# A change to a kernel

A Trainium2 kernel in Tile. Each change is traced through the code before it is run; then its result is given, and at the end why.

## The reference

~~~python
import jax, jax.numpy as jnp
from jax import lax
import numpy as np
D_MODEL = 1024
BATCH = 1
SEQ = 1024
DEPTH = 1
CHUNK = 64
RET_HEADS = 4
RET_QK_DIM = 256
RET_V_DIM = 256
RET_QK = RET_HEADS * RET_QK_DIM
RET_V = RET_HEADS * RET_V_DIM
POOL_WINDOWS = (2, 4, 8, 16)
POOL_GROUPS = 4
POOL_GROUP_DIM = 256
POOL_WIDTH = POOL_GROUPS * POOL_GROUP_DIM
N_BRANCH = 2
IN_WIDTH = 2 * RET_QK + 2 * RET_V + POOL_WIDTH + N_BRANCH * D_MODEL
D_FF = 2816
ROPE_BASE = 10000.0
NORM_EPS = 1e-6
FFN_RES_WEIGHT = 0.5
kernel_name = "hybrid_retention_pool_macaron"
def rmsnorm(x, g):
    xf = x.astype(jnp.float32)
    y = xf * lax.rsqrt(jnp.mean(xf * xf, axis=-1, keepdims=True) + NORM_EPS)
    return (y * g.astype(jnp.float32)).astype(x.dtype)
def swiglu_ffn(x, w_in, w_out):
    gate, up = jnp.split(x @ w_in, 2, axis=-1)
    return (jax.nn.silu(gate) * up) @ w_out
def rotary(x):
    s, d = x.shape[1], x.shape[-1]
    half = d // 2
    inv_freq = ROPE_BASE ** (-jnp.arange(half, dtype=jnp.float32) / half)
    ang = jnp.arange(s, dtype=jnp.float32)[:, None] * inv_freq[None, :]
    cos = jnp.cos(ang)[None, :, None, :].astype(x.dtype)
    sin = jnp.sin(ang)[None, :, None, :].astype(x.dtype)
    x1, x2 = x[..., :half], x[..., half:]
    return jnp.concatenate([x1 * cos - x2 * sin, x1 * sin + x2 * cos], axis=-1)
def retention(q, k, v):
    b, s, h, dk = q.shape
    dv = v.shape[-1]
    nc = s // CHUNK
    log_gamma = jnp.log(1.0 - 2.0 ** (-5.0 - jnp.arange(h, dtype=jnp.float32)))
    idx = jnp.arange(CHUNK, dtype=jnp.float32)
    inner_decay = jnp.exp(log_gamma[:, None, None] * jnp.abs(idx[:, None] - idx[None, :]))
    q_decay = jnp.exp(log_gamma[None, :] * (idx[:, None] + 1.0))
    k_decay = jnp.exp(log_gamma[None, :] * (CHUNK - 1.0 - idx[:, None]))
    chunk_decay = jnp.exp(log_gamma * CHUNK)
    qc = q.reshape(b, nc, CHUNK, h, dk)
    kc = k.reshape(b, nc, CHUNK, h, dk)
    vc = v.reshape(b, nc, CHUNK, h, dv)
    scores = jnp.einsum("bnchd,bnshd->bnhcs", qc, kc) * inner_decay[None, None]
    inner = jnp.einsum("bnhcs,bnshe->bnche", scores, vc)
    def step(state, inp):
        q_i, k_i, v_i = inp
        cross = jnp.einsum("bchd,bhde->bche", q_i * q_decay[None, :, :, None], state)
        new_state = state * chunk_decay[None, :, None, None] + jnp.einsum(
            "bchd,bche->bhde", k_i * k_decay[None, :, :, None], v_i)
        return new_state, cross
    state0 = jnp.zeros((b, h, dk, dv), jnp.float32)
    xs = (qc.transpose(1, 0, 2, 3, 4), kc.transpose(1, 0, 2, 3, 4), vc.transpose(1, 0, 2, 3, 4))
    _, cross = lax.scan(step, state0, xs)
    out = inner + cross.transpose(1, 0, 2, 3, 4)
    return out.reshape(b, s, h, dv)
def multiscale_pool(p, w_group, scale):
    b, s, _ = p.shape
    pf = p.astype(jnp.float32).reshape(b, s, POOL_GROUPS, POOL_GROUP_DIM)
    cs = jnp.concatenate([jnp.zeros((b, 1, POOL_GROUPS, POOL_GROUP_DIM), jnp.float32),
                          jnp.cumsum(pf, axis=1)], axis=1)
    t = jnp.arange(s, dtype=jnp.float32)
    outs = []
    for g, w in enumerate(POOL_WINDOWS):
        cs_g = cs[:, :, g]
        shifted = jnp.pad(cs_g[:, : s + 1 - w], ((0, 0), (w - 1, 0), (0, 0)))
        count = jnp.minimum(t + 1.0, float(w))[None, :, None]
        outs.append((cs_g[:, 1:] - shifted) / count - pf[:, :, g])
    pooled = jnp.stack(outs, axis=2)
    mixed = jnp.einsum("bsgc,gcd->bsgd", pooled, w_group.astype(jnp.float32))
    return (mixed.reshape(b, s, POOL_WIDTH) * scale.astype(jnp.float32)).astype(p.dtype)
def setup_inputs(seed: int = 0) -> dict:
    key = jax.random.key(seed)
    ks = jax.random.split(key, 20)
    f32 = jnp.float32
    def nrm(k, shape, fan_in):
        return jax.random.normal(k, shape, f32) * (fan_in ** -0.5)
    def gain(k, shape):
        return 1.0 + 0.02 * jax.random.normal(k, shape, f32)
    return {
        "x": jax.random.normal(ks[0], (BATCH, SEQ, D_MODEL), f32),
        "norm_ffn1": gain(ks[1], (DEPTH, D_MODEL)),
        "ffn1_w_in": nrm(ks[2], (DEPTH, D_MODEL, 2 * D_FF), D_MODEL),
        "ffn1_w_out": nrm(ks[3], (DEPTH, D_FF, D_MODEL), D_FF),
        "norm_mix": gain(ks[4], (DEPTH, D_MODEL)),
        "w_in": nrm(ks[5], (DEPTH, D_MODEL, IN_WIDTH), D_MODEL),
        "gate_bias": 0.02 * jax.random.normal(ks[6], (DEPTH, N_BRANCH, D_MODEL), f32),
        "pool_w": nrm(ks[7], (DEPTH, POOL_GROUPS, POOL_GROUP_DIM, POOL_GROUP_DIM), POOL_GROUP_DIM),
        "pool_scale": gain(ks[8], (DEPTH, POOL_WIDTH)),
        "w_ret_up": nrm(ks[9], (DEPTH, RET_V, D_MODEL), RET_V),
        "w_pool_up": nrm(ks[10], (DEPTH, POOL_WIDTH, D_MODEL), POOL_WIDTH),
        "w_out": nrm(ks[11], (DEPTH, D_MODEL, D_MODEL), D_MODEL),
        "norm_ffn2": gain(ks[12], (DEPTH, D_MODEL)),
        "ffn2_w_in": nrm(ks[13], (DEPTH, D_MODEL, 2 * D_FF), D_MODEL),
        "ffn2_w_out": nrm(ks[14], (DEPTH, D_FF, D_MODEL), D_FF),
        "norm_final": gain(ks[15], (D_MODEL,)),
    }
def reference(x, norm_ffn1, ffn1_w_in, ffn1_w_out, norm_mix, w_in, gate_bias, pool_w,
              pool_scale, w_ret_up, w_pool_up, w_out, norm_ffn2, ffn2_w_in, ffn2_w_out,
              norm_final):
    b, s, _ = x.shape
    split_points = [RET_QK, 2 * RET_QK, 2 * RET_QK + RET_V, 2 * RET_QK + 2 * RET_V,
                    2 * RET_QK + 2 * RET_V + POOL_WIDTH]
    h = x
    for l in range(DEPTH):
        h = h + FFN_RES_WEIGHT * swiglu_ffn(rmsnorm(h, norm_ffn1[l]), ffn1_w_in[l], ffn1_w_out[l])
        u = rmsnorm(h, norm_mix[l])
        proj = u @ w_in[l]
        q, k, v, g_ret, p, gates = jnp.split(proj, split_points, axis=-1)
        q = rotary(q.reshape(b, s, RET_HEADS, RET_QK_DIM))
        k = rotary(k.reshape(b, s, RET_HEADS, RET_QK_DIM)) * (RET_QK_DIM ** -0.5)
        v = v.reshape(b, s, RET_HEADS, RET_V_DIM)
        ret = retention(q.astype(jnp.float32), k.astype(jnp.float32), v.astype(jnp.float32))
        ret = ret * lax.rsqrt(jnp.mean(ret * ret, axis=-1, keepdims=True) + NORM_EPS)
        ret = ret.reshape(b, s, RET_V).astype(proj.dtype) * jax.nn.silu(g_ret)
        pool_out = multiscale_pool(p, pool_w[l], pool_scale[l])
        gate = jax.nn.sigmoid(gates.reshape(b, s, N_BRANCH, D_MODEL) + gate_bias[l])
        merged = gate[:, :, 0] * (ret @ w_ret_up[l]) + gate[:, :, 1] * (pool_out @ w_pool_up[l])
        h = h + merged @ w_out[l]
        h = h + FFN_RES_WEIGHT * swiglu_ffn(rmsnorm(h, norm_ffn2[l]), ffn2_w_in[l], ffn2_w_out[l])
    return rmsnorm(h, norm_final)
_drawn_inputs = setup_inputs
def setup_inputs(seed=0):
    import zlib
    import numpy as np
    out = dict(_drawn_inputs(seed))
    spreads = {}
    factors = {'norm_ffn1': 5.562,
     'norm_mix': 3.919,
     'gate_bias': 8.0,
     'pool_scale': 20.9,
     'norm_ffn2': 21.38,
     'norm_final': 8.187}
    for name, (base, spread) in spreads.items():
        noise = np.random.default_rng([zlib.crc32(name.encode()), seed]).standard_normal(out[name].shape)
        drawn = base * np.exp(spread * noise) if base else spread * noise
        out[name] = __import__('jax').numpy.asarray(drawn.astype(out[name].dtype))
    for name, factor in factors.items():
        out[name] = (out[name] * factor).astype(out[name].dtype)
    return out
~~~

## The kernel

This version passes the check below. Parts that the changes do not touch are left out, as marked.

~~~python
from collections import deque
from contextlib import ExitStack, nullcontext
from itertools import chain
import numpy as np
import concourse.bass as bass
from concourse import mybir
from concourse._compat import with_exitstack
F32 = mybir.dt.float32
F32R = mybir.dt.float32r
BF16 = mybir.dt.bfloat16
AF = mybir.ActivationFunctionType
ALU = mybir.AluOpType
ADD, SUB, MUL = ALU.add, ALU.subtract, ALU.mult
P = 128
S = 1024
D = 1024
KT = D // P
H = S // 2
# ... lines 19 to 25 left out
V_FFN1, V_MIX, V_FFN2, V_FINAL, V_SCALE, V_B0, V_B1, V_ONE = (i * KT for i in range(8))
# ... lines 27 to 36 left out
class Flow:
    def __init__(self):
        self.back, self.rate = deque(), 2
    def run(self, steps):
        ahead = deque()
        for step in chain(steps, [None] * LOOK):
# ... lines 43 to 45 left out
            if len(ahead) > LOOK:
                done = ahead.popleft()
# ... lines 48 to 54 left out
    def until(self, ready):
        while not ready():
            self.back.popleft()()
    def add(self, *work):
        self.back.extend(work)
@with_exitstack
def block_kernel(ctx: ExitStack, tc, x, x_tok, vecs, f1_in, f1_out, w_in, w_v, pool_w, w_ret, w_pool, w_o,
# ... lines 62 to 64 left out
    tt = nc.vector.tensor_tensor
    stt = nc.vector.scalar_tensor_tensor
    act = nc.scalar.activation
    copy = nc.scalar.copy
    soon = tc.high_priority
    flow = Flow()
# ... lines 71 to 73 left out
    dr = ctx.enter_context(tc.tile_pool(name="dr", bufs=1, space=bass.MemoryType.DRAM))
# ... lines 75 to 77 left out
        return sb.tile([P, 2, H], F32R, tag="tl", bufs=N_TL, name=name)
    def wt(name):
        return sb.tile([P, 2, 8, P], F32R, tag="wt", bufs=N_WT, name=name)
    def raw(name):
        return sb.tile([P, S], F32, tag="raw", bufs=N_RAW, name=name)
    def tl(name):
        return sb.tile([P, S], F32, tag="tl", bufs=N_TL, name=name)
    def t4(name):
        return sb.tile([P, S], F32, tag="t4", bufs=N_T4, name=name)
# ... lines 87 to 92 left out
    def load(dst, src):
        nc.sync.dma_start(dst, src)
    def spill(name, n, width=S):
        return [dr.tile([P, width], F32, tag=f"{name}{i}", name=f"{name}{i}") for i in range(n)]
    def half(t, j):
        return t[:, j * H : (j + 1) * H]
# ... lines 99 to 104 left out
        act(hi, src, AF.Copy, scale=by)
        stt(lo, src, by, hi.bitcast(F32), MUL, SUB)
    def operand(src, name):
        m = mv(name)
        split(m[:, 0], m[:, 1], src)
        return m
    def weights(src, name):
        w = wt(name)
        n = src.shape[-1] // P
        split(flat(w, 0, n), flat(w, 1, n), src)
        return w
    def mm3(dst, w, m, start, stop):
        mm(dst, w[0], m[0], start=start, stop=False, skip_group_check=True)
        mm(dst, w[0], m[1], start=False, stop=False, skip_group_check=True)
        mm(dst, w[1], m[0], start=False, stop=stop, skip_group_check=True)
# ... lines 120 to 195 left out
    class Next(Norm):
        def __init__(self, name, gain, keep=None, within=2):
# ... lines 198 to 202 left out
        def quarter(self, mt, tokens, src):
            self.tiles[mt, tokens.start // H] = src
            if self.keep is not None:
                load(self.keep[mt][:, tokens], src)
            self.square(mt, tokens, src)
        def put(self, n, i, src, by=None):
            m = mv(f"{self.name}{n}{i}")
            if by is None:
                split(m[:, 0], m[:, 1], src)
            else:
                split_scaled(m[:, 0], m[:, 1], src, by)
            self.M[n, i] = m
        def g(self, mt, v=None):
            v = vec if v is None else v
            return v[:, self.gain + mt : self.gain + mt + 1]
        def r11(self, i):
            self.put("R11", i, self.tiles[i, 0], self.g(i))
        def r12(self, i):
            self.put("R12", i, self.tiles[i, 1], self.g(i))
        def r22(self, i):
            R22 = self.tiles[i + 4, 1]
            act(R22, R22, AF.Copy, scale=self.g(i + 4))
        def t2(self, i):
            R11, R12, R22 = self.tiles[i, 0], self.tiles[i, 1], self.tiles[i + 4, 1]
            t1 = self.t1s[i] = c2(f"{self.name}t1{i}")
            tt(t1, R12, R11, SUB)
            stt(R11, t1, self.g(i, neg), R22, MUL, ADD)
            self.put("T2", i, R11)
        def t1(self, i):
            self.put("T1", i, self.t1s.pop(i), self.g(i))
        def t3(self, i):
            R12, R22 = self.tiles[i, 1], self.tiles[i + 4, 1]
            stt(R12, R12, self.g(i, neg), R22, MUL, ADD)
            self.put("T3", i, R12)
        def r21(self, i):
            self.put("R21", i, self.tiles[i + 4, 0], self.g(i + 4))
        def p22(self, i):
            self.put("R22", i, self.tiles[i + 4, 1])
        def inner(self, n):
            near, far = slice(0, HD), slice(HD, H)
            R = [self.M["R22", i] for i in range(4)]
            at = {"x11": (0, near), "x12": (0, far), "x21": (2, near), "x22": (2, far), "t3": (0, far)}
            form = lambda x: [(R[at[x][0] + z], at[x][1]) for z in range(2)]
            def less(d, a, b):
                tt(d, a[0], b[0], SUB)
                q = c2(f"{self.name}less{len(self.raws)}")[:, :HD]
                tt(q, a[1], b[1], SUB)
                tt(d, d, q, ADD)
            def less_whole(d, a, t):
                tt(d, a[0], t, SUB)
                tt(d, d, a[1], ADD)
# ... lines 254 to 260 left out
            name, make = (("t1", lambda d, z: less(d, part("x12", z), part("x11", z))),
                          ("t2", lambda d, z: less_whole(d, part("x22", z), self.raws["t1"][:, halves[z]])),
                          ("t4", lambda d, z: less_whole(d, part("x21", z), self.raws["t2"][:, halves[z]])),
                          ("t3", lambda d, z: less(d, part("x22", z), part("x12", z))))[n]
# ... lines 265 to 267 left out
            if name == "t3":
                for z, (m, sl) in enumerate(form("t3")):
                    split(*parts(m, sl), t[:, halves[z]])
                self.M["in", "t3"] = form("t3")
# ... lines 272 to 275 left out
        def t4_(self, i):
            R21, T2 = self.tiles[i + 4, 0], self.tiles[i, 0]
            stt(R21, R21, self.g(i + 4), T2, MUL, SUB)
            self.put("T4", i, R21)
        def work(self, *steps):
            for f in steps:
                for i in range(4):
                    flow.add(lambda f=f, i=i: f(i))
        def stats(self, sums=None):
            def go():
                r = inverse_root(sums if sums is not None else token_sums(self.ssq, range(8), self.name), D, self.name)
                self.r_tok = r
                rb = t4(f"{self.name}rb")
                spread_by_dma(r, self.name, rb)
                self.rb = rb
            flow.add(go)
        def operand(self, n, i):
            flow.until(lambda: (n, i) in self.M)
            return self.M[n, i]
        def rms(self):
            flow.until(lambda: self.rb is not None)
# ... lines 297 to 303 stand in the diff
        def fresh(n):
            return raw(f"{tag}{n}")[:, :width]
        def blocks():
            needs = {0: ("L11",), 1: ("L21", "L22"), 2: ("L21", "L22"), 3: ("L21", "L22"), 4: ("L12",), 5: ("L12",), 6: ("L22",)}
            for name in dict.fromkeys(name for n in order for name in needs[n]):
                t[name] = fresh(name)
                load(t[name], src[("L11", "L21", "L22", "L12").index(name)])
        def sums():
            if "S1" in t:
                return
            t["S1"] = fresh("S1")
            tt(t["S1"], t["L21"], t["L22"], ADD)
            t["S3"] = t.pop("L21")
            tt(t["S3"], t["L11"], t["S3"], SUB)
        def s2():
            if "S2" not in t:
                t["S2"] = t.pop("L11")
                tt(t["S2"], t["S1"], t["S2"], SUB)
        def s4():
            s2()
            t["S4"] = t["S2"]
# ... lines 325 to 330 stand in the diff
                    s2()
                t["w", n] = weights(t[n], f"{tag}w{n}")
            return go
        def prod(z, dst, w, m, start, stop):
            for i in range(4):
                mm3(G[z][dst], parts(t["w", w], 4 * z + i), parts(nx.operand(m, i)), start and i == 0, stop and i == 3)
        def u(z, n):
            G[z][n] = c2(f"{outs[z][0]}{n}")
            return G[z][n]
        def b1(z):
            g, name = G[z], outs[z][0]
            g["a"] = bank(f"{name}a")
            prod(z, "a", "L11", "R11", True, False)
            g["b"] = sum_bank(f"{name}b")
            with soon():
                copy(g["b"], g["a"])
        def b6(z):
            prod(z, "b", "S2", "T2", False, False)
            with soon():
                copy(u(z, "v"), G[z]["b"])
        def fourth(z):
            if "b5" in G[z] and "p7" in G[z]:
                with soon():
                    outs[z][1]((1, 1), G[z]["b"], G[z]["p7"])
        def b5(z):
            prod(z, "b", "S1", "T1", False, False)
            G[z]["b5"] = True
            fourth(z)
        def b7(z):
            G[z]["e"] = bank(f"{outs[z][0]}e")
            prod(z, "e", "S3", "T3", True, False)
            with soon():
                copy(u(z, "p7"), G[z]["e"])
            fourth(z)
        def b2(z):
            prod(z, "a", "L12", "R21", False, True)
            with soon():
                outs[z][1]((0, 0), G[z]["a"], None)
        def second(z, extra=None):
            with soon():
                outs[z][1]((0, 1), G[z]["b"], extra)
            ended(z)
        def b3(z):
            prod(z, "b", "S4", "R22", False, True)
            second(z)
        def b4(z):
            prod(z, "e", "L22", "T4", False, True)
            with soon():
                outs[z][1]((1, 0), G[z]["e"], G[z]["v"])
            ended(z)
        def ended(z):
            G[z]["ends"] = G[z].get("ends", 0) + 1
            if G[z]["ends"] == 2:
                outs[z][2]()
        near, far = slice(0, HD), slice(HD, H)
        def prep_inner():
            s4()
            a = t["S4"]
            o = t["L12"] if ("w", "L12") in t else fresh("in")
            a0, a1, b0, b1 = (a[:, n * HD : (n + 1) * HD] for n in range(4))
            d0, d1, e0, e1 = (o[:, n * HD : (n + 1) * HD] for n in range(4))
            tt(d0, b0, b1, ADD)
            tt(d1, d0, a0, SUB)
            tt(e0, a0, b0, SUB)
            tt(e1, a1, d1, SUB)
            wa, wo = weights(a, f"{tag}wS4"), weights(o, f"{tag}win")
            t["in"] = {"p1": (wa, 0), "p2": (wa, 2), "p4": (wa, 6), "p5": (wo, 0), "p6": (wo, 2), "p7": (wo, 4),
                       "p3": (wo, 6)}
        def small(dst, n, x, start):
            w, k = t["in"][n]
            flow.until(lambda: ("in", x) in nx.M)
            for z, (m, at) in enumerate(nx.M["in", x]):
                mm3(dst, parts(w, k + z), parts(m, at), start and z == 0, z == 1)
        def body_inner():
            x, y = bank(f"{tag}x")[:, near], bank(f"{tag}y")[:, near]
            ea, eb = c2(f"{tag}ea"), c2(f"{tag}eb")
            A, B = G[0]["b"], G[1]["b"]
            small(x, "p1", "x11", True)
            with soon():
                copy(ea[:, near], x)
            small(A[:, near], "p2", "x21", False)
            small(y, "p5", "t1", True)
            small(x, "p6", "t2", False)
            with soon():
                copy(ea[:, far], x)
                tt(ea[:, far], y, ea[:, far], ADD)
            small(A[:, far], "p3", "x22", False)
            small(B[:, near], "p4", "t4", False)
            second(0, ea)
            small(x, "p7", "t3", False)
            with soon():
                copy(eb[:, near], x)
                tt(eb[:, far], y, eb[:, near], ADD)
            second(1, eb)
# ... lines 425 to 430 stand in the diff
              steps(prep("S3", sums), b7), steps(prep("L12"), b2), None, steps(prep("L22"), b4)]
        by[5] = [(prep_inner, body_inner)] if inner else steps(prep("S4", s4), b3)
        return by
    def in_turn(nx, made, first=range(7), middle=(0, 3, 1, 4, 2, 5, 6), final=(0, 1, 3, 2, 5, 4, 6), apart=0):
        made = list(made)
        for k, p in enumerate(made):
            order = first if k == 0 else final if p is made[-1] else middle
            by = p(order, 0 < nx.within <= k)
            late = apart if p is made[-1] else 0
            for z, n in enumerate(order[: 7 - late]):
                if (k + 1, z) == (nx.within, 1):
                    flow.add(*(lambda i=i: nx.inner(i) for i in range(3)))
                yield from by[n]
                if (k + 1, n) == (nx.within, 5):
                    yield none, lambda: flow.add(lambda: nx.inner(3))
            for z in range(2):
                for n in order[7 - late :]:
                    yield by[n][z]
    def plain(M, nk, src, name, evac):
        t = {}
        for q in range(0, nk, 4):
            def prep(q=q):
                if q == 0:
                    r = raw(f"{name}raw")
                    load(r[:, : nk * P], src)
                    t["w"] = weights(r[:, : nk * P], f"{name}w")
            def body(q=q):
                if q == 0:
                    t["dst"] = [bank(f"{name}d{j}") for j in range(2)]
                for i in range(4):
                    w = parts(t["w"], q + i)
                    m = [parts(M(q + i)[j]) for j in range(2)]
                    first, final = q + i == 0, q + i == nk - 1
                    for j in range(2):
                        mm(t["dst"][j], w[0], m[j][0], start=first, stop=False)
                        mm(t["dst"][j], w[0], m[j][1], start=False, stop=False)
                    for j in range(2):
                        mm(t["dst"][j], w[1], m[j][0], start=False, stop=final)
                if q + 4 == nk:
                    evac(t["dst"])
            yield prep, body
    def ffn_in(nx, w, ops, name, start=None):
        R, T, B, T4 = ops
        hid = {}
        def group(g):
            gate_up = []
            def evac(which, in0, in1):
                if not gate_up:
                    new = tl if start and g == 0 else t4
                    gate_up.extend((new(f"{name}g{g}"), new(f"{name}u{g}")))
                tile, j = which
                dst = half(gate_up[tile], j)
                if in1 is not None:
                    tt(dst, in0, in1, ADD)
                elif tile == 0 and nx.rb is not None:
                    tt(dst, in0, half(nx.rb, j), MUL)
                    return
                else:
                    copy(dst, in0)
                if tile == 0:
                    flow.add(lambda: tt(dst, dst, half(nx.rms(), j), MUL))
            def end():
                gate, up = gate_up
                def swish():
                    act(gate, gate, AF.Silu)
                flow.add(lambda: tt(up, up, nx.rms(), MUL), swish, lambda: tt(up, gate, up, MUL))
# ... lines 497 to 502 left out
                def w1():
                    e["n"], e["m"] = t4(f"{name}n{k}"), c2(f"{name}m{k}")
                    tt(half(e["n"], 0), R12, R11, SUB)
                    tt(half(e["n"], 1), R22, R12, SUB)
                    load(B[k], e["n"])
                def w2():
                    tt(R12, R22, half(e["n"], 0), SUB)
                    load(R[k], lo)
                    load(T[k], hi)
                def w3():
                    tt(e["m"], R21, R12, SUB)
# ... lines 514 to 517 left out
        done = ops_done.setdefault(name, set())
# ... lines 519 to 527 left out
    def plain_group(nx, blocks, name, evac, end):
        t, w = {}, {}
        def step(o, i, j):
            def prep():
                if j == 0:
                    if i == 0:
                        w[o] = wt(f"{name}w{o}")
                    split(flat(w[o], 0, 4, 4 * i), flat(w[o], 1, 4, 4 * i), blocks[2 * o + i])
# ... lines 536 to 548 left out
    def ffn_out(ops, ready, w, res, name, sink, end, final=None):
        R, T, B, T4 = ops
        t, acc = {}, {}
        S1, S2, S3 = {}, {}, {}
# ... lines 553 to 559 left out
        def block(n, k):
            r = raw(f"{name}L{n}{k}")[:, : wide(k)]
            load(r.rearrange("p (k c) -> p k c", c=H), w[n, k : min(k + 2, FH)].rearrange("k p c -> p k c"))
            return r
# ... lines 564 to 578 left out
        def of(t, k):
            return half(t, k % 2)
        def w2(k):
            L12 = block(3, k)
# ... lines 583 to 594 left out
        def p6(k):
            L11, L21, L22 = (of(b, k) for b in t["x"])
            s1, s2, s3 = (of(s[k - k % 2], k) for s in (S1, S2, S3))
# ... lines 598 to 615 left out
        def step(n, f, k, where, start, after):
            o = {}
            def prep():
                o["w"], X = f(k)
                o["m"] = operand(X, f"{name}{n}m{k}")
# ... lines 621 to 635 left out
        def quarter(mt, j):
            return at(mt, slice(j * H, (j + 1) * H))
# ... lines 638 to 646 left out
        def onto(mt, j, where, i, last=True):
# ... lines 648 to 682 left out
        flow.rate = 1
# ... lines 684 to 686 left out
        flow.rate = 2
# ... lines 688 to 699 left out
        def near(k):
            def prep():
                l = both("L22", k, lambda z: w[2, z])
                r = both("T4", k, lambda z: T4[z])
                L[k], X[k] = (operand(v, f"{name}p4{n}{k}") for v, n in ((l, "w"), (r, "m")))
# ... lines 705 to 740 left out
    first = Next("n1", V_FFN1, within=3)
# ... lines 742 to 745 left out
        for mt in mts:
# ... lines 747 to 764 left out
        flow.add(lambda t=t: x_square(t))
    first.stats(x_sums)
    ops1 = spill("r", FH), spill("t", FH), spill("b", FH), spill("m", FH, H)
    h1, h2 = spill("h1", KT), spill("h2", KT)
    qs, ks, vs, gs, pooled = (spill(n, KT) for n in ("q", "k", "v", "g", "p"))
    gates = spill("gt", 2 * KT)
    pm, ret = spill("pm", KT), spill("ret", KT)
# ... lines 772 to 794 left out
    def project(kind, n):
        name = f"{kind}{n}"
        pair = []
        scaled = kind in "gpt"
        def evac(which, in0, in1):
            if not pair:
                pair.extend((t4(f"{name}A"), t4(f"{name}B")))
            tile, j = which
            dst = half(pair[tile], j)
            if in1 is None:
                if scaled:
                    tt(dst, in0, half(mix.rms(), j), MUL)
                else:
                    copy(dst, in0)
                return
            tt(dst, in0, in1, ADD)
            if scaled:
                tt(dst, dst, half(mix.rms(), j), MUL)
# ... lines 813 to 829 left out
        def keep(dst):
            for i, z in enumerate(pair):
                load(dst[2 * n + i], z)
            stored.add(name)
# ... lines 834 to 838 left out
        def gate(i):
            z, mt = pair[i], 2 * n + i
            act(z, z, AF.Sigmoid, bias=vec[:, V_B0 + mt : V_B0 + mt + 1])
            load(gates[mt], z)
            if i:
                stored.add(name)
# ... lines 845 to 872 left out
    def values(order, inner):
        L11, L21, L22, L12 = range(4)
        raws, w, b, U = {}, {}, {}, {}
        def block(n, h):
            r = raw(f"v_{n}{h}_{len(w)}")
            load(r, w_v[n, h])
            return r
# ... lines 880 to 884 left out
        def p6(h):
            l21, l22 = block(L21, h), block(L22, h)
# ... lines 887 to 892 left out
        def p3(h):
            if h == 0:
                whole(h)
            l12, s2 = block(L12, h), raws.pop(("a", h))
            tt(l12, l12, s2, SUB)
            return l12
        def p7(h):
            l11, l21 = block(L11, h), block(L21, h)
# ... lines 901 to 909 left out
        def of(key, t):
# ... lines 911 to 917 left out
        def keep(o, j, key, t):
            v = of(key, t)
            for z in range(2):
                load(vs[2 * (2 * o + z) + j][:, t * HD : (t + 1) * HD], v[:, z * HD : (z + 1) * HD])
            if t == 3:
                stored.update(f"v{2 * o + z}{j}" for z in range(2))
                if (o, j) == (0, 0):
                    flow.add(units[0].loads, units[0].operands, pools[0][0])
                if (o, j) == (0, 1):
                    flow.add(pools[1][0], pools[2][0])
# ... lines 928 to 938 left out
        def product(name, form, where, start, after):
            def prep(h):
                w[name, h] = weights(name(h), f"vw{len(w)}")
# ... lines 942 to 963 left out
    def projections():
        def pair(n):
# ... lines 966 to 974 left out
        flow.rate = 2
    M = {}
    def pool(n):
        Mg, w = {}, []
        def prep():
            await_stored(f"p{n}")
            for i in range(2):
                r = t4(f"pl{n}{i}")
                load(r, pooled[2 * n + i])
                Mg[i] = [operand(half(r, j), f"pl{n}{i}{j}") for j in range(2)]
            r = c2(f"pw{n}")
            load(r, pool_w[n])
            w.append(weights(r, f"pw{n}"))
# ... lines 988 to 1001 left out
    def pool_up():
        for mt in range(KT):
            def evac(dst, mt=mt):
                gt = raw(f"pg{mt}")
                await_stored(f"t{(KT + mt) // 2}")
                load(gt, gates[KT + mt])
                for j in range(2):
                    tt(half(gt, j), dst[j], half(gt, j), MUL)
                load(pm[mt], gt)
            yield from plain(M.get, KT, w_pool[mt], f"pu{mt}", evac)
    def fillers():
        for n, (prep, body) in enumerate(pools):
# ... lines 1014 to 1020 left out
    class Unit:
# ... lines 1022 to 1068 left out
            self.sa = sb.tile([P, 2, H], F32R, tag="t4", bufs=N_T4, name=f"sma{self.name}")
# ... lines 1070 to 1072 left out
        def turned(self):
# ... lines 1074 to 1076 left out
            for z in range(2):
                m = mv(f"vt{self.name}{z}")
                for t in range(2):
                    n = 2 * z + t
                    sl = slice(t * HD, (t + 1) * HD)
                    split_scaled(m[:, 0, sl], m[:, 1, sl], self.src["v"][:, n * HD : (n + 1) * HD],
                                 col(self.vs, 4 * self.nh + n))
                self.V.append(m)
            for z in range(2 - self.nh):
# ... lines 1086 to 1093 left out
                self.kt.append(m)
        def cell(self, b, t):
            return b[:, t * HD : (t + 1) * HD]
        def span(self, z, state, states):
            ob = bank(f"ob{self.name}{z}")
            for j, t, m, o in ((0, 0, self.sa, 2 * z * P), (0, 1, self.sa, 2 * z * P + P), (1, 1, self.sb, z * P)):
                mm3(self.cell(ob, t), parts(m, slice(o, o + P)), parts(self.V[z], slice(j * HD, (j + 1) * HD)),
                    j == 0 and t == 0, j == t and state is None)
            if state is not None:
                for t in range(2):
                    o = (2 * z + t) * P
                    for i in range(2):
                        mm3(self.cell(ob, t), parts(self.Q[i], slice(o, o + P)),
                            parts(state, slice(i * HD, (i + 1) * HD)), False, i == 1)
            last = self.nh == 1 and z == 1
            if not last:
                begun = state is not None
                for i in range(2):
                    for j in range(2):
                        o = j * HD + i * P
                        mm3(self.cell(states, i), parts(self.kt[z], slice(o, o + P)),
                            parts(self.V[z], slice(j * HD, (j + 1) * HD)), not begun and i == 0 and j == 0, j == 1)
                state = sb.tile([P, 2, H], F32R, tag="t4", bufs=N_T4, name=f"state{self.name}{z}")
                split(state[:, 0], state[:, 1], states)
            if z == 0:
                self.O[self.nh] = t4(f"o{self.name}")
            o = self.O[self.nh]
            copy(half(o, z), ob)
# ... lines 1122 to 1126 left out
        def first(self, before):
# ... lines 1128 to 1137 left out
                    for t in range(4):
                        sl = self.O[nh][:, t * HD : (t + 1) * HD]
                        act(sl, sl, AF.Copy, scale=col(r, 4 * nh + t))
        def finish(self, last=False):
            for i in range(2):
                await_stored(f"g{self.h}")
                g = (tl if last else t4)(f"rg{self.h}{i}")
                load(g, gs[2 * self.h + i])
                for nh in range(2):
                    b = bank(f"ot{self.h}{nh}{i}")
                    for t in range(4):
                        o = t * HD + i * P
                        nc.tensor.transpose(b[:, t * P : (t + 1) * P], self.O[nh][:, o : o + P], ident)
                    tt(half(g, nh), b, half(g, nh), MUL)
                if last:
# ... lines 1153 to 1158 stand in the diff
        for kt in range(6):
            r = t4(f"ret{kt}")
            load(r, ret[kt])
            up.tiles.update({(kt, j): half(r, j) for j in range(2)})
# ... lines 1163 to 1168 stand in the diff
                if f is not None:
                    yield f
        def first(n):
            if n + 1 < len(units):
                after = units[n + 1]
                if after.nh == 1:
                    after.follow(units[n])
                after.operands()
            units[n].first(units[n - 1])
        def turned(n):
            units[n].turned()
            if n + 1 < len(units):
                units[n + 1].loads()
        yield none, units[0].scores
        yield from fill()
        yield none, lambda: turned(0)
        yield from fill()
        for n, u in enumerate(units):
            yield none, lambda n=n: first(n)
            if n == 0:
                yield from fill()
            if n + 1 < len(units):
                yield none, units[n + 1].scores
# ... lines 1192 to 1197 stand in the diff
                yield none, lambda n=n: turned(n + 1)
            yield from fill(2 if n < 2 else 1)
        yield none, take
        yield from fill(2)
# ... lines 1202 to 1260 stand in the diff
        FAR = slice(HD, H)
        def __init__(self, name):
            super().__init__(name)
            self.O, self.before, self.sums, self.late = {}, {}, {}, []
        def quarter(self, mt, tokens, src):
            self.square(mt, tokens, src)
            act(src, src, AF.Copy, scale=fin_gain[:, mt : mt + 1])
        def tile(self, name):
            return sb.tile([P, S], F32, tag="mv", bufs=N_MV, name=f"{self.name}{name}")
        def small(self, name):
            return sb.tile([P, 8], F32, tag="st", bufs=10, name=f"{self.name}{name}")[:, :1]
        def turn(self, first, z, tiles):
            if not self.O:
                self.gain = self.tile("gain")
                load(self.gain, gain_row.to_broadcast([P, D]))
                self.O.update((z, self.tile(f"o{z}")) for z in range(2))
            b = bank(f"{self.name}turn{first}{z}")
            for i, t in enumerate(tiles):
                nc.tensor.transpose(b[:, i * P : (i + 1) * P], t, ident)
            if first:
                self.before[z] = c2(f"{self.name}before{z}")
                copy(self.before[z], b)
# ... lines 1283 to 1287 left out
            nc.vector.tensor_scalar(col(s, 2), col(s, 0), 1.0 / D, EPS, MUL, ADD)
        def rows(self, z, b):
            o, s, h = self.O[z], self.sums[z], c2(f"{self.name}h{z}")
            junk = c2(f"{self.name}junkb{z}")
            with soon():
                stt(h, b, 0.5, self.before[z], MUL, ADD)
# ... lines 1294 to 1301 left out
        def root(self, sums, name, plus=None):
# ... lines 1303 to 1306 left out
            act(r0, sums, AF.Sqrt, bias=eps if plus is None else plus, scale=1.0 / D)
            nc.vector.tensor_scalar(v, sums, 1.0 / D, EPS if plus is None else plus, MUL, ADD)
# ... lines 1309 to 1312 left out
            stt(r, t, -3.0, r1, ADD, MUL)
            return r
        def end(self, part, acc):
            tokens = (slice(H, S), slice(0, HD))[part]
            name, j, at = f"fin{part}", tokens.start // H, {}
            def stats():
                sums = token_sums(self.ssq, range(tokens.start // P, tokens.stop // P), name)
                r = self.root(sums, name)
                if part == 0:
                    at["b"] = c2(f"{name}b")
                    spread_by_dma(r, name, at["b"])
                else:
                    at["b"] = spread(r, name)
# ... lines 1326 to 1329 left out
            self.late.extend(lambda n=n: scale(n) for n in range(KT // 2))
            flow.add(stats)
            if part:
                flow.add(*self.late)
    fin = Last("n4")
    def second():
        for n, step in enumerate(ffn_in(ffn2, f2_in, ops2, "c")):
            flow.rate = 1 if n < 14 else 2
            yield step
    flow.run(chain(ffn1(), projections(), retention(), merge(), second(),
                   ffn_out(ops2, ops_done.setdefault("c", set()), f2_out, h2, "d", fin.quarter, fin.end, fin)))
    flow.some(-1)
def tables():
# ... lines 1343 to 1345 left out
    ang = (np.arange(S, dtype=f)[None, :] * inv[:, None]).astype(f)
# ... lines 1347 to 1366 left out
def lay_out(i):
    def tiles(w):
        k, n = w.shape
        return w.reshape(k // P, P, n // P, P).transpose(2, 1, 0, 3).reshape(n // P, P, k)
    def quads(w, groups):
        t = tiles(w).reshape(-1, P, 2, H)
        at = ((0, 0), (1, 0), (1, 1), (0, 1))
        return np.stack([np.stack([np.concatenate([t[g[o], :, i] for g in groups[n : n + 2]], axis=1) for o, i in at])
                         for n in range(0, len(groups), 2)])
    def columns(w):
        t = w.reshape(2, 2, 2, P, 2, H)
        at = ((0, 0), (1, 0), (1, 1), (0, 1))
        return np.stack([t[i, :, :, :, o].transpose(0, 2, 1, 3).reshape(2, P, S) for o, i in at])
    def halves(w):
        t = w.reshape(2, FH, P, 2, H)
        return np.stack([t[0, :, :, 0], t[0, :, :, 1], t[1, :, :, 1], t[1, :, :, 0]])
    swiglu = lambda pairs: [(g, g + FT) for gs in pairs for g in gs]
    first = {"q": 0, "k": KT, "g": 3 * KT, "p": 4 * KT, "t": 5 * KT}
    mixer = [(first[kind] + 2 * n, first[kind] + 2 * n + 1) for kind, n in ORDER]
    rope, decay, consts = tables()
    cols = [i["norm_ffn1"], i["norm_mix"], i["norm_ffn2"], i["norm_final"], i["pool_scale"], i["gate_bias"],
            np.ones(D, np.float32)]
    vecs = np.concatenate([np.asarray(v).reshape(-1, P) for v in cols]).T
    return {
        "x": np.asarray(i["x"]).reshape(S, D).T.reshape(KT, P, S),
        "x_tok": np.asarray(i["x"]).reshape(8, P, D),
        "vecs": vecs,
        "f1_in": quads(i["ffn1_w_in"][0], swiglu(SWIGLU_FIRST)),
        "f1_out": halves(i["ffn1_w_out"][0]),
        "w_in": quads(i["w_in"][0], mixer),
        "w_v": columns(i["w_in"][0][:, 2 * D : 3 * D]),
# ... lines 1398 to 1404 stand in the diff
        "rope": rope,
        "decay": decay,
        "consts": consts,
    }
def kernel(**inputs):
    import concourse.bacc as bacc
    import concourse.tile as tile
    from concourse.bass_utils import run_bass_kernel_spmd as run
    arrays = {n: np.ascontiguousarray(a) for n, a in lay_out({k: np.asarray(v) for k, v in inputs.items()}).items()}
    nc = bacc.Bacc("TRN2", target_bir_lowering=False, num_devices=1, dynamic_dma_scratch_size=1024)
    args = [nc.dram_tensor(f"in_{n}", a.shape, F32, kind="ExternalInput").ap() for n, a in arrays.items()]
    args.append(nc.dram_tensor("out_0", (KT, P, S), F32, kind="ExternalOutput").ap())
    with tile.TileContext(nc) as tc:
        block_kernel(tc, *args)
    r = run(nc, [{f"in_{n}": a for n, a in arrays.items()}], core_ids=[0])
    o = r.results[0]["out_0"].reshape(D, S)
    out = o.T.copy()
    out[HD:H] = o[:, HD:H].reshape(HD, D)
    return out.reshape(1, S, D)
~~~

## The check

Each version is built for the chip and then run in the instruction-level simulator with its race detector on. The run must end, and the outputs must be finite and agree with the reference within bounds. A version can fail by a data race, a semaphore race, a deadlock, NaN or inf, wrong values, a read of memory that it has not written, or a refusal by the build. The simulator fills memory that was never written with NaN and refuses most reads of bytes that still belong to an earlier tile. Tile gives a tile its slot at its first write; tiles of one tag take their slots in the order in which the code first writes them, while other ready work may be reordered; a deadlock over slots is found when the kernel is built.

## Change 1, to the kernel above

~~~diff
--- before.py
+++ after.py
@@ -297,7 +297,7 @@
             return self.rb
     def none():
         pass
-    def strassen(nx, src, outs, order, inner=False):
+    def strassen(nx, src, outs, order, inner=False, ready=False):
         t, G = {}, [{} for _ in outs]
         width = len(outs) * H
         tag = outs[0][0]
@@ -325,6 +325,10 @@
             tt(t["S4"], t["L12"], t["S4"], SUB)
         def prep(n, make=None):
             def go():
+                if ready:
+                    t["w", n] = wt(f"{tag}w{n}")
+                    load(t["w", n].bitcast(F32), src[n])
+                    return
                 if make:
                     make()
                 if n == "S2":
@@ -425,6 +429,8 @@
         def steps(f, body):
             return [(none if z else f, lambda z=z: body(z)) for z in range(len(outs))]
         def first_prep():
+            if ready:
+                return prep("L11")()
             blocks()
             t["w", "L11"] = weights(t["L11"], f"{tag}wL11")
         by = [steps(first_prep, b1), steps(prep("S2", sums), b6), steps(prep("S1", sums), b5),
@@ -1153,6 +1159,38 @@
                     up.tiles.update({(2 * self.h + i, j): half(g, j) for j in range(2)})
                 else:
                     load(ret[2 * self.h + i], g)
+    o_forms = [{n: dr.tile([P, 2, 8, P], F32, tag=f"of{k}{n}", name=f"of{k}{n}")
+                for n in ("L11", "S2", "S1", "S3", "L12", "S4", "L22")} for k in range(2)]
+    def out_weights(k):
+        t = {}
+        def block(n):
+            r = raw(f"o{k}{n}_{len(t)}")
+            t[len(t)] = r
+            load(r, w_o[k, n])
+            return r
+        def keep(n, r):
+            load(o_forms[k][n], weights(r, f"ow{k}{n}").bitcast(F32))
+        def l11():
+            keep("L11", block(0))
+        def s1():
+            t["S"] = block(1)
+            tt(t["S"], t["S"], block(2), ADD)
+            keep("S1", t["S"])
+        def s2():
+            tt(t["S"], t["S"], block(0), SUB)
+            keep("S2", t["S"])
+        def s4():
+            tt(t["S"], block(3), t["S"], SUB)
+            keep("S4", t["S"])
+        def s3():
+            r = block(0)
+            tt(r, r, block(1), SUB)
+            keep("S3", r)
+        def l12():
+            keep("L12", block(3))
+        def l22():
+            keep("L22", block(2))
+        return l11, l12, s3, s1, s2, s4, l22
     units = [Unit(h, nh) for h in range(NH) for nh in range(2)]
     up = Next("ru", V_ONE, within=0)
     def take():
@@ -1163,6 +1201,7 @@
         up.work(up.r11)
     def retention():
         filler = fillers()
+        coming = chain(out_weights(0), out_weights(1))
         def fill(n=1):
             for _ in range(n):
                 f = next(filler, None)
@@ -1192,6 +1231,8 @@
             yield none, u.second
             if n == 0:
                 yield from fill()
+            if n:
+                flow.add(*(f for _, f in zip(range(2), coming)))
             if u.nh == 0 and n:
                 yield none, units[n - 1].finish
             if n + 1 < len(units):
@@ -1202,59 +1243,74 @@
         yield none, lambda: units[-1].finish(True)
         yield none, lambda: up.work(up.r22, up.t2, up.t1, up.t3, up.r21, up.p22, up.t4_)
         yield from fill(2 * KT)
-    MG = {}
+    mg = Next("mg", V_ONE, within=0)
     def group(i):
-        pair = []
+        pair, G, done = [], {}, []
         name = f"ru{i}"
+        order = [(1, 1), (0, 0), (0, 1), (1, 0)] if i < 2 else [(0, 0), (1, 1), (1, 0), (0, 1)]
+        def gate(which):
+            z, j = which
+            mt = i + 4 * z
+            g = G[which] = tl(f"rg{mt}{j}")
+            load(half(g, 0), half(gates[mt], j))
+            load(half(g, 1), half(pm[mt], j))
         def evac(which, in0, in1):
             if not pair:
                 pair.extend((t4(f"{name}A"), t4(f"{name}B")))
-            tile, j = which
-            dst = half(pair[tile], j)
+                gate(which)
+            n = order.index(which)
+            if n < 3:
+                gate(order[n + 1])
+            z, j = which
+            dst, g = half(pair[z], j), G[which]
+            mg.tiles[i + 4 * z, j] = dst
             if in1 is None:
-                copy(dst, in0)
+                tt(dst, in0, half(g, 0), MUL)
             else:
                 tt(dst, in0, in1, ADD)
-        def gate(z):
-            mt, t = i + 4 * z, pair[z]
-            g, o = tl(f"rgt{mt}"), raw(f"rpm{mt}")
-            load(g, gates[mt])
-            load(o, pm[mt])
-            for j in range(2):
-                flow.add(lambda j=j: tt(half(t, j), half(t, j), half(g, j), MUL),
-                         lambda j=j: tt(half(t, j), half(t, j), half(o, j), ADD))
-            def put():
-                MG[mt] = [operand(half(t, j), f"mg{mt}{j}") for j in range(2)]
-            flow.add(put)
+                flow.add(lambda: tt(dst, dst, half(g, 0), MUL))
+            flow.add(lambda: tt(dst, dst, half(g, 1), ADD))
+            done.append(which)
+            forms = {(0, 0): [mg.r11], (1, 1): [mg.p22], (1, 0): [mg.r21]}.get(which, [])
+            if which != (1, 0) and len({(0, 0), (0, 1), (1, 1)}.intersection(done)) == 3:
+                forms += [mg.t2, mg.t3, mg.t1]
+            if len(done) == 4:
+                forms += [mg.t4_]
+            flow.add(*(lambda f=f: f(i) for f in forms))
+        return name, evac, none
+    def output(i):
+        pair = []
+        name = f"wo{i}"
+        def begun():
+            if not pair:
+                pair.extend(t4(f"{name}{z}") for z in range(2))
+                for z in range(2):
+                    load(pair[z], h1[i + 4 * z])
+        def evac(which, in0, in1):
+            begun()
+            z, j = which
+            mt, dst = i + 4 * z, half(pair[z], j)
+            tt(dst, in0, dst, ADD)
+            if in1 is not None:
+                flow.add(lambda: tt(dst, dst, in1, ADD))
+            flow.add(lambda: ffn2.quarter(mt, slice(j * H, (j + 1) * H), dst))
+            if (z, j) == (0, 0):
+                flow.add(lambda: ffn2.r11(i))
+            if (z, j) == (1, 1):
+                flow.add(lambda: ffn2.r22(i))
+            if (z, j) == (0, 1):
+                flow.add(lambda: ffn2.t2(i), lambda: ffn2.t1(i))
         def end():
-            for z in range(2):
-                gate(z)
+            if i == 3:
+                ffn2.work(ffn2.t3)
+                ffn2.stats()
+                ffn2.work(ffn2.r21, ffn2.p22, ffn2.t4_)
         return name, evac, end
-    PAIRED = (0, 4, 1, 5, 2, 6, 3, 7)
-    def merged(n):
-        mt = PAIRED[n]
-        flow.until(lambda: mt in MG)
-        return MG[mt]
     def merge():
         yield from in_turn(up, (lambda *how, n=n: strassen(up, [w_ret[n, k] for k in range(4)], [group(2 * n), group(2 * n + 1)], *how)
                                 for n in range(2)), middle=(0, 3, 1, 4, 2, 6, 5), final=(0, 3, 1, 4, 2, 6, 5), apart=2)
-        for mt in PAIRED:
-            def evac(dst, mt=mt):
-                base, h = tl(f"h1_{mt}"), t4(f"h2_{mt}")
-                load(base, h1[mt])
-                for j in range(2):
-                    tt(half(h, j), dst[j], half(base, j), ADD)
-                for j in range(2):
-                    flow.add(lambda j=j: ffn2.quarter(mt, slice(j * H, (j + 1) * H), half(h, j)))
-                i = mt - 4
-                if i >= 0:
-                    flow.add(lambda: ffn2.r11(i), lambda: ffn2.r22(i), lambda: ffn2.t2(i),
-                             lambda: ffn2.t1(i))
-                if mt == 7:
-                    ffn2.work(ffn2.t3)
-                    ffn2.stats()
-                    ffn2.work(ffn2.r21, ffn2.p22, ffn2.t4_)
-            yield from plain(merged, KT, w_o[mt], f"wo{mt}", evac)
+        yield from in_turn(mg, (lambda *how, n=n: strassen(mg, o_forms[n], [output(2 * n), output(2 * n + 1)], *how, ready=True)
+                                for n in range(2)), first=(0, 4, 3, 1, 2, 6, 5), final=(0, 4, 3, 1, 2, 5, 6), apart=0)
     ffn2 = Next("n3", V_FFN2, h2)
     ops2 = spill("r2", FH), spill("t2", FH), spill("b2", FH), spill("m2", FH, H)
     class Last(Norm):
@@ -1398,7 +1454,7 @@
         "pool_w": i["pool_w"][0].reshape(4, 2, P, 2 * P).transpose(0, 2, 1, 3).reshape(4, P, 4 * P),
         "w_ret": quads(i["w_ret_up"][0], [(n, n + 4) for n in range(4)]),
         "w_pool": tiles(i["w_pool_up"][0]),
-        "w_o": tiles(i["w_out"][0]).reshape(KT, P, 2, 4, P).transpose(0, 1, 3, 2, 4).reshape(KT, P, D),
+        "w_o": quads(i["w_out"][0], [(n, n + 4) for n in range(4)]),
         "f2_in": quads(i["ffn2_w_in"][0], swiglu(SWIGLU)),
         "f2_out": halves(i["ffn2_w_out"][0]),
         "gain_row": np.asarray(i["norm_final"]).reshape(1, D),
~~~

### Trace

1. The diff in order.
- `strassen` gains `ready`. In that mode `prep` takes a `wt` tile, fills it by DMA from `src[n]`, and `first_prep` uses the same route.
- `o_forms` is 2 x 7 DRAM tiles `[P, 2, 8, P]` in pool `dr`. `out_weights(k)` yields seven closures using tags `raw` and `wt`.
- `retention` adds two of those closures to the flow per unit, for n >= 1.
- `mg`, a `Next` with gain V_ONE and within=0, replaces `MG`.
- `group` multiplies and adds quarter by quarter with `tl` tiles, and queues forms in tag `mv`.
- `output` evacuates the w_o product onto h1 in `t4` tiles and feeds `ffn2`.
- `merge` runs a second `in_turn`. Host `w_o` becomes `quads`, shape (2, 4, P, 1024).

2. Weight algebra. The blocks are L11, L21, L22, L12 at indices 0..3, both in `quads` and in the old `.index` call. The old code gives S1 = L21+L22, S3 = L11-L21, S2 = S1-L11, S4 = L12-S2. The new `s1` gives block(1)+block(2). `s2` subtracts block(0) from it, `s4` gives block(3)-S, and `s3` gives block(0)-block(1). In-place use of `t["S"]` is safe for meaning, because `keep("S1", ...)` reads it before `s2` overwrites it and Tile orders that. The return order l11, l12, s3, s1, s2, s4, l22 keeps s1 before s2 before s4.

3. Are all 14 closures queued? `zip(range(2), coming)` draws from `range` first, so its end swallows nothing from `coming`. Units number 8 (4 heads x 2). n=0 is skipped and n=1..7 gives 7 x 2 = 14. n=1 takes l11, l12; n=4 takes l22 and the second l11; n=7 takes the second s4 and l22. The count is exact.

4. Are they traced before the preps that read `o_forms`? The preps run ahead by LOOK. Every `up` product calls `flow.until(lambda: (n, i) in self.M)`. The closing `up.work(...)` is added after n=7's closures, and the queue is FIFO. Two strassens of 14 step pairs come before the first mg body, and popping up's T4 forms empties everything in front of it. LOOK itself is not printed, but it would have to span most of merge to break this. Tile then orders the DRAM write before the read.

5. Shapes and engines of the two DMAs. `weights(r, ...)` sees 1024/128 = 8 blocks, so it writes all of `[P,2,8,P]`, and the DRAM tile matches. Both sides are float32 after `.bitcast(F32)`. The Trainium skill's DMA page says a cast, which any float32r destination counts as, belongs to the GpSimd queue. `load` is on `nc.sync`, so the bitcast is what keeps this legal. The bits are already the split high and low parts, so values survive the round trip. Could the builder object that a float32r matmul operand was produced by a float32 DMA? No printed line shows such a check, and the Trainium skill does not say; this stays a residual risk.

6. Ready names. `by` needs L11, S2, S1, S3, L12, S4, L22, and each is a key of `o_forms[k]`. `prod` indexes `4 * z + i` up to 7. Since within is 0, `0 < nx.within <= k` is False and the `inner` additions never match, so `prep_inner` is not entered; with `ready`, `first_prep` returns before `blocks`.

7. Group order. For k=0, `first=range(7)`: b1, b6, b5, b7 fires fourth -> (1,1); b2 -> (0,0); b3 -> (0,1); b4 -> (1,0). This matches the list for i < 2. For k=1, (0,3,1,4,2,6,5): b1, b7, b6, b2 -> (0,0), b5 -> (1,1), b4 -> (1,0), b3 -> (0,1). This matches the other list. So `gate(order[n + 1])` always loads the tile that the next evacuation looks up, and `apart=2` keeps that order within each z.

8. Group values. With `in1` None the product is multiplied at once; otherwise it is summed and the multiply is queued, and then half(g, 1), holding pm, is added. `gate` fills both halves of `g` before either read. pm[mt] is stored by filler bodies, which precede merge bodies; `fill(2 * KT)` sits at the end of retention, and the remainder of `fillers` is left out.

9. mg forms. r11 is queued after (0,0)'s add, and t2, which overwrites R11, comes later. The set test reaches 3 exactly once, and `which != (1, 0)` stops a repeat. t2, t3, t1: t3 overwrites R12 only after t2 has read it. For i<2 the last evacuation is (1,0), giving r21, t4_. For i>=2 the last is (0,1), giving t2, t3, t1, t4_, with r21 queued earlier. `t4_` reads T2 from tiles[i,0], written by then. Skipping r22 is harmless since the gain is one. All seven names land in `mg.M`.

10. Output side. `first=(0,4,3,1,2,6,5)`: (0,0), (1,1) after b5, (1,0), (0,1). b4 needs `v` from b6 and `e` from b7, and both are earlier. The final order (0,4,3,1,2,5,6) gives (0,0), (1,1), (0,1), (1,0). In both, `ffn2.t2` at (0,1) follows r11 and r22. `quarter` is queued after the deferred `in1` add, so h2 receives the full sum. `end` for i=3 comes last, and stats follow every square. The closure variables z, j, dst, in1 are local to each call.

11. PSUM. b1 copies `a` to `b`, then b2 adds into `a` with start False. Tile orders the read before the write on that bank. `b` is engine-seeded, and the skill's PSUM page warns that the seed survives only where the has_written bit is set. That rests on the banks of `sum_bank`, whose lines are left out; each bank's sequence of writes within `b` is the same b1, b6, b5, b3, with start False in the products. Deferred `in1` reads are of SBUF tiles (`v`, `p7`), not banks, so one VectorE instruction reads at most one PSUM tensor.

12. Slots, `mv`. up and mg each need 7 x 4 = 28 tiles, and up already holds 28 through its second strassen, so N_MV >= 28. With exactly 28, groups 0 and 1 want 14 during up's k=1. Its products release R11, T3, T2, R21, 16 slots, by the fourth. The remaining mg forms wait for T1, T4, R22, whose products need none of them. ffn2's early forms then wait for mg's R11 and R21, released by the first two products of k=1, before any p7 copy needs a `c2`.

13. Slots, `t4`: mg holds 8 pair tiles, each freed by `t4_`. Output pairs take those places, and ffn2's 8 were held before too. `tl`: an evacuation frees its own gate tile without waiting for the next. `raw`: S is held across s1, s2, s4 while each needs one more; strassen already keeps five raw tiles, so that fits, and the closures precede up's forms in the flow. `wt` tiles of `keep` wait only for their DMA. No cycle appears.

14. Weighing. Algebra, counts, order keys and form sequence all close. The riskiest new access is the prep DMA of `o_forms`, closed by the FIFO flow and `flow.until` on up's forms. What remains open is unseen slot counts and a builder rule on float32r producers. The forecast is that the version passes.

Verdict before the run: it passes the check (chance of passing: 76 in 100).

### Result

The version passed the check.

## Why change 1 passed

A near version produced NaN or inf:

~~~text
NonfiniteError: of0S3_251 has 262144 nan elements, 100%
~~~

From that version to this one:

~~~diff
--- before.py
+++ after.py
@@ -1233,5 +1233,5 @@
                 yield from fill()
             if n:
-                flow.add(*(f for f, _ in zip(coming, range(2))))
+                flow.add(*(f for _, f in zip(range(2), coming)))
             if u.nh == 0 and n:
                 yield none, units[n - 1].finish
~~~

The easiest place to break was the hand-off of `out_weights` closures to the flow. In `ready` mode `prep` only loads `src[n]`; nothing recomputes a form, so all 14 `o_forms` tiles need their `keep`. The passing line `zip(range(2), coming)` asks `range` first: when it ends, nothing is drawn from `coming`. Units n=1..7 thus queue 7 x 2 = 14 closures.

The near version wrote `zip(coming, range(2))`. There `zip` draws a third closure before `range` reports its end, and that closure is lost. At n=1 it queues `l11` and `l12` and drops `s3`; by recount the later drops are `s4` of k=0, then `l12` and `s2` of k=1, leaving 10 queued. The message names `of0S3_251`, the tile of the first dropped closure, with 262144 = 128 x 2 x 8 x 128 elements, all NaN: the whole tile was never written. The load in `prep` is the likely reader. The deciding rule is Python's argument order in `zip`, from the code; the NaN fill is the checker's.

Timing is held by the first-in, first-out flow: the closures precede the closing `up.work(...)`, whose forms `flow.until` needs before the first `mg` body.

The trace in hindsight. The forecast was right. Step 3 decided it: it named the draw order of `zip` and counted 7 x 2 = 14, exactly what the near version breaks. Step 4 rested on the unprinted `LOOK`, step 8 on left-out `fillers` lines, step 11 on the unprinted `sum_bank`, steps 12 and 13 on unprinted slot counts. The pass settles, for this build and simulator, the doubt of step 5 about a float32 DMA feeding a float32r matmul operand, and shows that the slots suffice and that the forms are written before they are read. It settles nothing about a chip; not run there.

To carry over. When a change hands work from a shared iterator out in batches through `zip`, check which argument is drawn first and count the items delivered against the tiles read later, since a dropped item leaves its DRAM tile unwritten.
